# A change to a kernel

A Trainium2 kernel in Tile. Each change is traced through the code before it is run; then its result is given, and at the end why.

## The inputs

From the reference program:

~~~python
D_MODEL = 1024
BATCH = 1
SEQ = 256
DEPTH = 2
CTX_LEN = 256
GRID_W = 64
N_DIFF_HEADS = 4
DIFF_HEAD_DIM = 64
DIFF_V_DIM = 2 * DIFF_HEAD_DIM
DIFF_WIDTH = N_DIFF_HEADS * DIFF_V_DIM
ROPE_FREQS = DIFF_HEAD_DIM // 4
ROPE_THETA = 10000.0
Q_BLOCK = 128
POOL_WINDOWS = (2, 4, 8, 16)
N_POOL_GROUPS = len(POOL_WINDOWS)
POOL_GROUP_DIM = D_MODEL // 8
POOL_WIDTH = N_POOL_GROUPS * POOL_GROUP_DIM
MIX_WIDTH = DIFF_WIDTH + POOL_WIDTH
MIX_IN_WIDTH = 3 * DIFF_WIDTH + POOL_WIDTH
CONV_WIDTH = 31
CONV_CH = D_MODEL
D_FF = 2816
N_MOD = 9
N_EVEN = (DEPTH + 1) // 2
N_ODD = DEPTH // 2
ALPHA = (2.0 * DEPTH) ** 0.25
BETA = (8.0 * DEPTH) ** -0.25
FFN_HALF = 0.5
LN_EPS = 1e-5
kernel_name = 'hybrid_diffattn_pool_conformer_dit'
_first_inputs = setup_inputs
~~~

The reference program's inputs, by name, type and shape:

~~~text
x: float32 [1, 256, 1024]
c: float32 [1, 1024]
ctx: float32 [1, 256, 1024]
c_ctx: float32 [1024]
w_ada: float32 [2, 1024, 9216]
b_ada: float32 [2, 9216]
ln_g: float32 [2, 3, 1024]
ln_b: float32 [2, 3, 1024]
w_ffn_in: float32 [2, 2, 1024, 5632]
w_ffn_out: float32 [2, 2, 2816, 1024]
w_mix_in: float32 [1, 1024, 2048]
w_mix_out: float32 [1, 1024, 1024]
lam_q1: float32 [1, 64]
lam_k1: float32 [1, 64]
lam_q2: float32 [1, 64]
lam_k2: float32 [1, 64]
subln_g: float32 [1, 128]
w_pool: float32 [1, 4, 128, 128]
pool_scale: float32 [1, 512]
w_c1: float32 [1, 1024, 2048]
b_c1: float32 [1, 2048]
w_dw: float32 [1, 31, 1024]
b_dw: float32 [1, 1024]
conv_ln_g: float32 [1, 1024]
conv_ln_b: float32 [1, 1024]
w_c2: float32 [1, 1024, 1024]
b_c2: float32 [1, 1024]
~~~

## The kernel

This version passes the check below.

~~~python
import math
from contextlib import ExitStack
import concourse.bass as bass
import concourse.tile as tile
from concourse import mybir
from concourse.masks import make_identity
from concourse._compat import with_exitstack
F32 = mybir.dt.float32
F32R = mybir.dt.float32r
AF = mybir.ActivationFunctionType
ALU = mybir.AluOpType
AX = mybir.AxisListType
PSUM = bass.MemoryType.PSUM
P = 128
D = 1024
KT = D // P
SEQ = 256
DFF = 2816
NFF = DFF // P
NH = 4
DEPTH = 2
EPS = 1e-5
ALPHA = (2.0 * DEPTH) ** 0.25
TAPS = 31
HALO = TAPS // 2
WINS = (2, 4, 8, 16)
HOLD = 5
HP = 700
NSEL = 24
NADA = 3
DVE_CONV = 5
SHARE = 18
CO = {}
_n = 0
for _name, _w in (("c", 8), ("cc", 8), ("lng", 48), ("lnb", 48), ("cvg", 8), ("cvb", 8), ("bc1", 16), ("bdw", 8),
                  ("psc", 4), ("sub", 1), ("bad", 16)):
    CO[_name] = _n
    _n += _w
NCOL = _n
@with_exitstack
def body(ctx: ExitStack, tc: tile.TileContext, out, a):
    nc = tc.nc
    act, dve, pool, pe = nc.scalar, nc.vector, nc.gpsimd, nc.tensor
    const = ctx.enter_context(tc.tile_pool(name="const", bufs=1))
    rawp = ctx.enter_context(tc.tile_pool(name="rawp", bufs=3))
    wp = ctx.enter_context(tc.tile_pool(name="wp", bufs=6))
    tp = ctx.enter_context(tc.tile_pool(name="tp", bufs=2))
    colp = ctx.enter_context(tc.tile_pool(name="colp", bufs=1))
    rowp = ctx.enter_context(tc.tile_pool(name="rowp", bufs=1))
    mmp = ctx.enter_context(tc.tile_pool(name="mmp", bufs=5, space=PSUM))
    trp = ctx.enter_context(tc.tile_pool(name="trp", bufs=2, space=PSUM))
    adp = ctx.enter_context(tc.tile_pool(name="adp", bufs=1, space=PSUM))
    def mmt(name):
        return mmp.tile([P, 512], F32, tag="mm", name=name)
    def trt(name):
        return trp.tile([P, 512], F32, tag="tr", name=name)
    cols = const.tile([P, NCOL], F32, name="cols")
    nc.sync.dma_start(cols, a["cols"])
    ident = const.tile([P, P], F32, name="ident")
    make_identity(nc, ident)
    ones = const.tile([P, P], F32R, name="ones")
    dve.memset(ones.bitcast(F32), 1.0)
    SEL = const.tile([P, NSEL + P], F32R, name="SEL")
    dve.memset(SEL.bitcast(F32), 0.0)
    dve.memset(SEL.bitcast(F32)[:, NSEL:NSEL + 1], 1.0)
    mhalf = const.tile([P, 4], F32, name="mhalf")
    dve.memset(mhalf, -0.5)
    binit = const.tile([P, 512], F32, name="binit")
    pool.memset(binit, 0.0)
    def col(name, i=0, n=1):
        return cols[:, CO[name] + i: CO[name] + i + n]
    sc = const.tile([P, 16], F32, name="sc")
    act.activation(sc, col("c", 0, 16), AF.Silu)
    XH = const.tile([P, KT, 512], F32R, name="XH")
    XL = const.tile([P, KT, 512], F32R, name="XL")
    h = [const.tile([P, D], F32, name=f"h{t}") for t in range(2)]
    jobs = []
    loaded = []
    ready = []
    taken = [0]
    def w_add(src, widths):
        jobs.append((src, widths))
    def pump_load(n):
        while len(loaded) < min(n, len(jobs)):
            i = len(loaded)
            src, widths = jobs[i]
            tot = sum(widths)
            r = rawp.tile([P, 2048], F32, tag="raw", name=f"raw{i}")
            dst = r[:, :tot]
            if len(src.shape) == 3:
                dst = dst.rearrange("p (q f) -> p q f", q=src.shape[1])
            nc.sync.dma_start(dst, src)
            loaded.append(r)
    qmap = []
    alt = {}
    def spare(pool, q0, n, tag, **kw):
        for q in range(q0, q0 + n):
            alt[q] = lambda name: pool.tile([P, 1024], F32R, tag=tag or name[:2] + "x", name=name, **kw)
    def pump_split(n):
        while len(ready) < min(n, len(qmap)):
            q = len(ready)
            ji, off, w = qmap[q]
            pump_load(ji + 1)
            r = loaded[ji]
            wh, wl = (alt[q](f"{x}{q}") if q in alt else wp.tile([P, 1024], F32R, tag=x, name=f"{x}{q}") for x in ("wh", "wl"))
            act.copy(wh[:, :w], r[:, off:off + w])
            dve.tensor_tensor(wl[:, :w], r[:, off:off + w], wh[:, :w].bitcast(F32), ALU.subtract)
            ready.append((wh, wl))
    def wnext(ahead=5):
        q = taken[0]
        taken[0] += 1
        pump_load(qmap[q][0] + 3)
        pump_split(q + ahead)
        return ready[q]
    def add_ffn(l, i, T, parts):
        for ks in parts:
            for ff in range(ks[0], ks[1], 2):
                if T == 2 and ff == 0:
                    for hh in range(2):
                        w_add(a["wfl"][2 * l + i - 1, :, hh * 2048:(hh + 1) * 2048], (1024, 1024))
                elif T == 4:
                    for j in range(2):
                        w_add(a["wfi"][l, i, ff + j].rearrange("u p f -> p u f"), (1024, 1024))
                else:
                    for u in range(2):
                        w_add(a["wfi"][l, i, ff:ff + 2, u].rearrange("j p f -> p j f"), (1024, 1024))
            for n in range(2):
                for k0 in range(ks[0], ks[1], 4):
                    nk = min(4, ks[1] - k0)
                    w_add(a["wfo"][l, i, n, :, k0 * 512:(k0 + nk) * 512], (1024,) * (nk // 2))
    PARTS4 = ((0, 8), (8, 16), (16, 22))
    PARTS2 = ((0, 22),)
    add_ffn(0, 0, 4, PARTS4)
    for g in range(2):
        w_add(a["wu"][2 * g:2 * g + 2].rearrange("j p f -> p j f"), (1024, 1024))
    for hd in range(0, NH, 2):
        w_add(a["wqk"][0, hd:hd + 2].rearrange("j p f -> p j f"), (1024, 1024))
    w_add(a["wqk"][1, 0:2].rearrange("j p f -> p j f"), (1024, 1024))
    for hh in range(2):
        w_add(a["wv"][:, hh * 2048:(hh + 1) * 2048], (1024, 1024))
    w_add(a["wqk"][1, 2:4].rearrange("j p f -> p j f"), (1024, 1024))
    w_add(a["wpool"], (512,))
    for kk in (1, 0):
        for n in range(2):
            w_add(a["wmo"][n, :, kk * 2048:(kk + 1) * 2048], (1024, 1024))
    add_ffn(0, 1, 2, PARTS2)
    add_ffn(1, 0, 2, PARTS2)
    for hh in range(2):
        w_add(a["wcl"][:, hh * 2048:(hh + 1) * 2048], (1024, 1024))
    for j in range(2, 8):
        w_add(a["wc1"][j].rearrange("u p f -> p u f"), (1024, 1024))
    for n in range(2):
        for kk in range(2):
            w_add(a["wc2"][n, :, kk * 2048:(kk + 1) * 2048], (1024, 1024))
    add_ffn(1, 1, 2, PARTS2)
    for ji, (_, widths) in enumerate(jobs):
        off = 0
        for w in widths:
            qmap.append((ji, off, w))
            off += w
    def mm3(ps, lh, ll, rh, rl, first, last):
        pe.matmul(ps, lh, rh, start=first, stop=False)
        pe.matmul(ps, lh, rl, start=False, stop=False)
        pe.matmul(ps, ll, rh, start=False, stop=last)
    def split(dh, dl, src):
        act.copy(dh, src)
        dve.tensor_tensor(dl, src, dh.bitcast(F32), ALU.subtract)
    mcol = {}
    mrow = {}
    bg = []
    cur_ada = [None]
    vid, vrow = {}, {}
    def ada_jobs(l, v, streams, gate=None):
        if gate is None:
            for s in streams:
                vid[l, v, s] = len(vid)
        for ch in range(2):
            st = {}
            def load(q, ch=ch, st=st):
                adap = cur_ada[0]
                st["raw", q] = adap.tile([P, 1024], F32, tag="adaraw", name=f"ada{l}{v}{ch}{q}", bufs=NADA)
                nc.sync.dma_start(st["raw", q], a["wada"][l, v, ch, q // 2, :, (q % 2) * 1024:(q % 2 + 1) * 1024])
            def unit(q, ch=ch, st=st):
                if q == 0:
                    o = v * D + ch * 512
                    nc.sync.dma_start(binit[0:1, :], a["b_ada"][l:l + 1, o:o + 512])
                    for s in streams:
                        st[s] = cur_ada[0].tile([P, 512], F32, tag="acc", name=f"acc{l}{v}{ch}{s}")
                for s in streams:
                    for k in range(2):
                        kk = q * 2 + k
                        src = binit if kk == 0 else st[s]
                        dve.scalar_tensor_tensor(st[s], st["raw", q][:, k * 512:(k + 1) * 512],
                                                 sc[:, s * 8 + kk: s * 8 + kk + 1], src, ALU.mult, ALU.add)
            def parts(ch=ch, st=st):
                adap = cur_ada[0]
                for s in streams:
                    ah = adap.tile([P, 512], F32R, tag="ah", bufs=1, name=f"ah{l}{v}{ch}{s}")
                    al = adap.tile([P, 512], F32R, tag="al", bufs=1, name=f"al{l}{v}{ch}{s}")
                    act.copy(ah, st[s])
                    pool.tensor_tensor(al, st[s], ah.bitcast(F32), ALU.subtract)
                    st["hl", s] = ah, al
            def fin(ch=ch, st=st, parts=parts):
                parts()
                for s in streams:
                    ah, al = st["hl", s]
                    if gate is not None:
                        if ch == 0:
                            mrow[l, v, s] = (rowp if v == 5 else cur_ada[0]).tile([P, D], F32, tag=f"grow{s}", name=f"grow{l}{v}{s}", bufs=1)
                        ps = trt(f"adps{l}{v}{ch}{s}")
                        pe.matmul(ps, ones, ah, start=True, stop=False)
                        pe.matmul(ps, ones, al, start=False, stop=True)
                        act.mul(mrow[l, v, s][:, ch * 512:(ch + 1) * 512], ps, gate)
                    else:
                        if not vrow:
                            vrow["ps"] = adp.tile([P, 512], F32, tag="ad", name="vrows")
                        r = 2 * vid[l, v, s] + ch
                        sel = SEL[:, NSEL - r:NSEL - r + P]
                        pe.matmul(vrow["ps"], sel, ah, start=r == 0, stop=False)
                        pe.matmul(vrow["ps"], sel, al, start=False, stop=r == NSEL - 1)
            for q in range(4):
                bg.append((lambda load=load, q=q: load(q), lambda unit=unit, q=q: unit(q), len(streams)))
            bg.append((None, fin, 0))
    def vec_cols():
        assert 2 * len(vid) == NSEL
        rows = cur_ada[0].tile([NSEL, 512], F32, tag="acc", name="vrow_sb")
        act.copy(rows, vrow["ps"][0:NSEL, :])
        tr = trt("vrow_tr")[:, 0:4 * NSEL]
        for j in range(4):
            pe.transpose(tr[:, j * NSEL:(j + 1) * NSEL], rows[:, j * P:(j + 1) * P], ident[0:NSEL, 0:NSEL])
        mc = colp.tile([P, NSEL // 2, 2, 4], F32, name="mc")
        dve.tensor_copy(mc, tr.rearrange("p (j v c) -> p v c j", j=4, c=2))
        for key, i in vid.items():
            mcol[key] = mc[:, i].rearrange("p c j -> p (c j)")
    rate = [0.0, 0.0]
    def bg_one():
        for pre, _, _ in bg[:NADA]:
            if pre is not None and id(pre) not in done:
                done[id(pre)] = pre
                pre()
        bg.pop(0)[1]()
    done = {}
    def pace(n):
        rate[0], rate[1] = sum(w for _, _, w in bg) / n, 0.0
    def bgstep():
        rate[1] += rate[0]
        while bg and rate[1] >= bg[0][2]:
            rate[1] -= bg[0][2]
            bg_one()
    bst = {}
    def ln_part(key, i, n, src):
        if key not in bst:
            bst[key] = tp.tile([P, n, 6], F32, tag="bst", name=f"bst{key}")
        dve.bn_stats(bst[key][:, i, :], src)
    def ln_scale(key):
        mv = tp.tile([P, 2], F32, tag="mv", name=f"mv{key}")
        dve.bn_aggr(mv, bst[key])
        rs = tp.tile([P, 1], F32, tag="rs", name=f"rs{key}")
        pool.tensor_scalar(rs, mv[:, 1:2], EPS, None, ALU.add)
        last_pow[0] = pool.tensor_tensor(rs, rs, mhalf[:, 0:1], ALU.pow)
        return mv, rs
    def ln_norm(t, key):
        mv, rs = ln_scale(key)
        for n in range(2):
            sl = slice(n * 512, (n + 1) * 512)
            dve.tensor_scalar(h[t][:, sl], h[t][:, sl], mv[:, 0:1], rs, ALU.subtract, ALU.mult)
    xmp = [None, 1]
    def to_x(src_of, tok0, A, B, func, name):
        xm = xmp[0].tile([P, KT, P], F32, tag="xm", bufs=xmp[1], name="xm" + name)
        for half in range(2):
            tr = trt(f"tr{name}{half}")
            for j in range(4):
                k = half * 4 + j
                pe.transpose(tr[:, j * P:(j + 1) * P], src_of[:, k * P:(k + 1) * P], ident)
            for j in range(4):
                k = half * 4 + j
                if func == AF.Identity and j % 2 == 0:
                    dve.tensor_scalar(xm[:, k, :], tr[:, j * P:(j + 1) * P], A[:, k:k + 1], B[:, k:k + 1], ALU.mult, ALU.add)
                else:
                    act.activation(xm[:, k, :], tr[:, j * P:(j + 1) * P], func, bias=B[:, k:k + 1], scale=A[:, k:k + 1])
            sl = slice(half * 4, half * 4 + 4)
            split(XH[:, sl, tok0:tok0 + P], XL[:, sl, tok0:tok0 + P], xm[:, sl, :])
    def mod_cols(l, v, s, ln):
        li, i = ln
        sh, scl = mcol[l, v, s], mcol[l, v + 1, s]
        A = colp.tile([P, 8], F32, name=f"mA{l}{v}{s}")
        B = colp.tile([P, 8], F32, name=f"mB{l}{v}{s}")
        o = (li * 3 + i) * 8
        pool.tensor_scalar(B, scl, 1.0, None, ALU.add)
        pool.tensor_tensor(A, B, col("lng", o, 8), ALU.mult)
        pool.tensor_tensor(B, B, col("lnb", o, 8), ALU.mult)
        pool.tensor_tensor(B, B, sh, ALU.add)
        return A, B
    later = []
    last_pow = [None]
    def affine(t, l, i, eng):
        for j, key in enumerate(("ln_g", "ln_b")):
            row = rowp.tile([P, D], F32, tag="lnrow", name=f"{key}{l}{i}{t}")
            pool.dma_start(row, a[key][l, i].partition_broadcast(P))
            for n in range(2):
                sl = slice(n * 512, (n + 1) * 512)
                eng.tensor_tensor(h[t][:, sl], h[t][:, sl], row[:, sl], (ALU.mult, ALU.add)[j])
    def flush():
        with tc.issue_after(last_pow[0].ins):
            while later:
                later.pop(0)()
    def evac(ps, t, n, G, last, alpha, name, key=None):
        sl = slice(n * 512, (n + 1) * 512)
        tmp = tp.tile([P, 512], F32, tag="t2", bufs=3, name="ev" + name)
        dve.tensor_tensor(tmp, ps, G[:, sl], ALU.mult)
        if alpha != 1.0:
            dve.scalar_tensor_tensor(h[t][:, sl], h[t][:, sl], alpha, tmp, ALU.mult, ALU.add)
        else:
            (dve if last else pool).tensor_tensor(h[t][:, sl], h[t][:, sl], tmp, ALU.add)
        if key is not None:
            ln_part(key, n, 2, h[t][:, sl])
    def out_mm(ps, t, lh, ll, tok0, k, kk, w, first, last):
        wh, wl = w
        sl = slice(tok0 + t * P, tok0 + (t + 1) * P)
        ws = slice(kk * 512, (kk + 1) * 512)
        mm3(ps, lh[:, k, sl], ll[:, k, sl], wh[:, ws], wl[:, ws], first, last)
    def ffn(st, l, i, T, parts, gv, prep, finish, lead):
        nm = f"f{l}{i}"
        W = T * P
        gp = st.enter_context(tc.tile_pool(name="gp" + nm, bufs=1))
        xmp[:] = gp, 1
        nk = 8 if T == 4 else 16
        GH = gp.tile([P, nk, W], F32R, name="GH" + nm)
        GL = gp.tile([P, nk, W], F32R, name="GL" + nm)
        if T == 2 and (l, i) != (DEPTH - 1, 1):
            spare(gp, taken[0] + 66 - HOLD, 2, None, bufs=2)
        def gslice(q, n, sl):
            if q < nk:
                return GH[:, q:q + n, sl], GL[:, q:q + n, sl]
            sl = slice(SEQ + sl.start, SEQ + sl.stop)
            return XH[:, q - nk:q - nk + n, sl], XL[:, q - nk:q - nk + n, sl]
        def group(ps):
            wh, wl = wnext()
            for k in range(KT):
                mm3(ps, wh[:, k * P:(k + 1) * P], wl[:, k * P:(k + 1) * P], XH[:, k, 0:W], XL[:, k, 0:W],
                    k == 0, k == KT - 1)
            bgstep()
        def act_mul(gps, ups, g, n, name):
            sg = tp.tile([P, 512], F32, tag="t2", bufs=3, name="sg" + name)
            act.activation(sg, gps, AF.Silu)
            dve.tensor_tensor(sg, sg, ups, ALU.mult)
            split(*g, sg.rearrange("p (j w) -> p j w", j=n))
        for p0, p1 in parts:
            for ff in range(p0, p1, 2):
                q = ff - p0
                if T == 4:
                    for j in range(2):
                        gps, ups = mmt(f"g{nm}{ff}{j}"), mmt(f"u{nm}{ff}{j}")
                        group(gps)
                        group(ups)
                        act_mul(gps, ups, gslice(q + j, 1, slice(0, W)), 1, f"{nm}{ff}{j}")
                elif lead and ff == 0:
                    ws = [wnext() for _ in range(4)]
                    tr = None
                    for t in range(T):
                        ps = mmt(f"l{nm}{t}")
                        for k in range(KT):
                            out_mm(ps, t, XH, XL, 0, k, k % 2, ws[k // 2], k == 0, k == KT - 1)
                        sg = tp.tile([P, 512], F32, tag="t2", bufs=3, name=f"lsg{nm}{t}")
                        act.activation(sg[:, 0:256], ps[:, 0:256], AF.Silu)
                        dve.tensor_tensor(sg[:, 0:256], sg[:, 0:256], ps[:, 256:512], ALU.mult)
                        tr = trt(f"ltr{nm}{t}")
                        for j in range(2):
                            pe.transpose(tr[:, j * P:(j + 1) * P], sg[:, j * P:(j + 1) * P], ident)
                        ts = slice(t * P, (t + 1) * P)
                        split(GH[:, 0:2, ts], GL[:, 0:2, ts], tr[:, 0:256].rearrange("p (j t) -> p j t", j=2))
                    flush()
                else:
                    gps, ups = mmt(f"g{nm}{ff}"), mmt(f"u{nm}{ff}")
                    for ps in (gps, ups):
                        for j in range(2):
                            group(ps[:, j * W:(j + 1) * W])
                    act_mul(gps, ups, gslice(q, 2, slice(0, W)), 2, f"{nm}{ff}")
            final = p1 == NFF
            for n in range(2):
                if final and n == 1:
                    while bg:
                        bg_one()
                    prep()
                pss = [mmt(f"o{nm}{p0}{n}{t}") for t in range(T)]
                qs = list(range(p0, p1, 2))
                hold = []
                for qi, k0 in enumerate(qs):
                    hold.append((k0, wnext()))
                    bgstep()
                    if final and n == 1 and len(qs) - HOLD <= qi < len(qs) - 1:
                        continue
                    for t in range(T):
                        for kq, w in hold:
                            for kk in range(2):
                                gh, gl = gslice(kq + kk - p0, 1, slice(t * P, (t + 1) * P))
                                out_mm(pss[t], 0, gh, gl, 0, 0, kk, w, kq == p0 and kk == 0, kq == qs[-1] and kk == 1)
                        if qi == len(qs) - 1:
                            with tc.high_priority(HP if final else 0):
                                evac(pss[t], t, n, mrow[gv(t)], final and n == 1, ALPHA if p0 == 0 else 1.0,
                                     f"{nm}{p0}{n}{t}", f"{nm}{t}" if final else None)
                                if final and n == 1:
                                    finish(t)
                    hold = []
    with ExitStack() as st0:
        sp = st0.enter_context(tc.tile_pool(name="sp", bufs=1))
        xts = [sp.tile([P, KT, SEQ], F32, name=f"xt{s}") for s in range(2)]
        def load_x(ch):
            cs = slice(ch * 4, ch * 4 + 4)
            for s in range(2):
                nc.sync.dma_start(xts[s][:, cs, :], a["xT"][s].rearrange("p (k t) -> p k t", k=KT)[:, cs, :])
        c4 = sp.tile([P, 2, KT, 2], F32, name="c4")
        scv = sc.rearrange("p (s k) -> p s k", s=2)
        for ch in range(2):
            cs = slice(ch * 4, ch * 4 + 4)
            for v in range(2):
                ps = mmt(f"st{v}{ch}")
                for hh in range(2):
                    aw = sp.tile([P, 2048], F32, tag="aw", name=f"aw{v}{ch}{hh}", bufs=3)
                    nc.sync.dma_start(aw, a["wada"][0, v, ch, hh])
                    for kk in range(4):
                        k = hh * 4 + kk
                        pe.matmul(ps[0:2, :], scv[:, :, k], aw[:, kk * 512:(kk + 1) * 512], start=k == 0, stop=k == KT - 1)
                if v == 1:
                    load_x(ch)
                    if ch == 0:
                        pump_load(1)
                r2 = sp.tile([2, 512], F32, tag="r2", name=f"r2{v}{ch}", bufs=2)
                act.copy(r2, ps[0:2, :])
                tr = trt(f"sttr{v}{ch}")
                for j in range(4):
                    pe.transpose(tr[:, j * 2:(j + 1) * 2], r2[:, j * P:(j + 1) * P], ident[0:2, 0:2])
                dve.tensor_copy(c4[:, v, cs, :], tr[:, 0:8].rearrange("p (j s) -> p j s", s=2))
                for s in range(2):
                    m = c4[:, v, cs, s]
                    dve.tensor_tensor(m, m, col("bad", v * 8 + ch * 4, 4), ALU.add)
                    if v == 1:
                        dve.tensor_scalar(m, m, 1.0, None, ALU.add)
            for s in range(2):
                xt = xts[s]
                for k in range(ch * 4, ch * 4 + 4):
                    A, B = c4[:, 1, k, s:s + 1], c4[:, 0, k, s:s + 1]
                    if k % 2 == 0:
                        dve.tensor_scalar(xt[:, k, :], xt[:, k, :], A, B, ALU.mult, ALU.add)
                    else:
                        act.activation(xt[:, k, :], xt[:, k, :], AF.Identity, bias=B, scale=A)
                    if k % 2:
                        sl = slice(k - 1, k + 1)
                        split(XH[:, sl, s * SEQ:(s + 1) * SEQ], XL[:, sl, s * SEQ:(s + 1) * SEQ], xt[:, sl, :])
    AB = {}
    with ExitStack() as st1:
        hp = st1.enter_context(tc.tile_pool(name="hp", bufs=1))
        h += [hp.tile([P, D], F32, name=f"h{t}") for t in range(2, 4)]
        def load_rows(t):
            src = a["x"] if t < 2 else a["ctx"]
            nc.sync.dma_start(h[t], src[(t % 2) * P:(t % 2 + 1) * P, :])
        cur_ada[0] = st1.enter_context(tc.tile_pool(name="ada00", bufs=2))
        ada_jobs(0, 2, (0, 1), gate=0.5)
        for t in range(4):
            bg.append((None, lambda t=t: load_rows(t), 0))
        for v in (0, 1, 3, 4, 6, 7):
            ada_jobs(1, v, (0,))
        for v in (6, 7):
            ada_jobs(0, v, (0,))
        ada_jobs(0, 3, (0, 1))
        ada_jobs(0, 4, (0, 1))
        ada_jobs(0, 5, (0,), gate=1.0)
        def prep():
            vec_cols()
            AB[0, 1, 0] = mod_cols(0, 3, 0, (0, 0))
            AB[0, 1, 1] = mod_cols(0, 3, 1, (0, 0))
            AB[0, 2, 0] = mod_cols(0, 6, 0, (0, 1))
            AB[1, 0, 0] = mod_cols(1, 0, 0, (0, 2))
            AB[1, 1, 0] = mod_cols(1, 3, 0, (1, 0))
            AB[1, 2, 0] = mod_cols(1, 6, 0, (1, 1))
        def finish(t):
            ln_norm(t, f"f00{t}")
            A, B = AB[0, 1, t // 2]
            to_x(h[t], t * P, A, B, AF.Identity, f"a{t}")
            if t < 2:
                later.append(lambda: affine(t, 0, 0, pool))
        pace(62)
        ffn(st1, 0, 0, 4, PARTS4, lambda t: (0, 2, t // 2), prep, finish, False)
    h = h[:2]
    with ExitStack() as st2:
        mp = st2.enter_context(tc.tile_pool(name="mp", bufs=1))
        m2 = st2.enter_context(tc.tile_pool(name="m2", bufs=2))
        xmp[:] = m2, 2
        cosT = mp.tile([P, SEQ], F32, name="cosT")
        nc.sync.dma_start(cosT, a["cosT"])
        sinT = mp.tile([P, SEQ], F32, name="sinT")
        nc.sync.dma_start(sinT, a["sinT"])
        perm = mp.tile([P, P], F32, name="perm")
        nc.sync.dma_start(perm, a["perm"])
        INV = m2.tile([P, 4, SEQ], F32, tag="pt", bufs=4, name="INV")
        nc.sync.dma_start(INV, a["inv"].partition_broadcast(P))
        lq = m2.tile([P, 4, 64], F32, tag="rh", name="lq")
        nc.sync.dma_start(lq, a["lam"].partition_broadcast(P))
        lam = mp.tile([P, 4], F32, name="lam")
        dve.tensor_tensor(lq[:, 0:2, :], lq[:, 0:2, :], lq[:, 2:4, :], ALU.mult)
        dve.tensor_reduce(lam[:, 0:2], lq[:, 0:2, :], AX.X, ALU.add)
        act.activation(lam[:, 0:2], lam[:, 0:2], AF.Exp)
        dve.tensor_tensor(lam[:, 2:3], lam[:, 1:2], lam[:, 0:1], ALU.subtract)
        lam_init = 0.8 - 0.6 * math.exp(-0.3 * 0)
        dve.tensor_scalar(lam[:, 2:3], lam[:, 2:3], -lam_init, None, ALU.add)
        subg = mp.tile([P, 1], F32, name="subg")
        dve.tensor_scalar(subg, col("sub"), 1.0 - lam_init, None, ALU.mult)
        def proj(ps, tok0, tok1):
            wh, wl = wnext()
            for k in range(KT):
                mm3(ps, wh[:, k * P:(k + 1) * P], wl[:, k * P:(k + 1) * P], XH[:, k, tok0:tok1], XL[:, k, tok0:tok1],
                    k == 0, k == KT - 1)
        UP = m2.tile([P, 4, 272], F32, tag="pt", bufs=4, name="UP")
        SA = m2.tile([P, 4, 272], F32, tag="pt", bufs=4, name="SA")
        SB = m2.tile([P, 4, 272], F32, tag="pt", bufs=4, name="SB")
        pool.memset(UP, 0.0)
        for g in range(4):
            psu = mmt(f"u{g}")[:, 0:SEQ]
            proj(psu, 0, SEQ)
            act.copy(UP[:, g, 8:8 + SEQ], psu)
        pool.tensor_tensor(SA[:, :, 0:271], UP[:, :, 0:271], UP[:, :, 1:272], ALU.add)
        pool.tensor_tensor(SB[:, 1:4, 0:269], SA[:, 1:4, 0:269], SA[:, 1:4, 2:271], ALU.add)
        pool.tensor_tensor(SA[:, 2:4, 0:265], SB[:, 2:4, 0:265], SB[:, 2:4, 4:269], ALU.add)
        pool.tensor_tensor(SB[:, 3, 0:257], SA[:, 3, 0:257], SA[:, 3, 8:265], ALU.add)
        PH = mp.tile([P, 4, SEQ], F32R, name="PH")
        PL = mp.tile([P, 4, SEQ], F32R, name="PL")
        for g, win in enumerate(WINS):
            src = (SA, SB)[g % 2]
            o = 8 - win // 2
            pool.tensor_tensor(INV[:, g, :], src[:, g, o:o + SEQ], INV[:, g, :], ALU.mult)
            pool.tensor_tensor(INV[:, g, :], INV[:, g, :], UP[:, g, 8:8 + SEQ], ALU.subtract)
        pool.tensor_copy(PH, INV)
        pool.tensor_tensor(PL, INV, PH.bitcast(F32), ALU.subtract)
        def rope(ps, dh, dl, scale, name):
            rh = m2.tile([P, SEQ], F32, tag="rh", name="rh" + name)
            act.copy(rh, ps)
            rot = trt("rot" + name)[:, 0:SEQ]
            pe.matmul(rot, perm, rh, start=True, stop=True)
            t1 = m2.tile([P, SEQ], F32, tag="rt1", bufs=1, name="rt1" + name)
            dve.tensor_tensor(t1, rh, cosT, ALU.mult)
            t2 = m2.tile([P, SEQ], F32, tag="rt2", bufs=1, name="rt2" + name)
            dve.tensor_tensor(t2, rot, sinT, ALU.mult)
            dve.tensor_tensor(t1, t1, t2, ALU.add)
            act.activation(dh, t1, AF.Copy, scale=scale)
            if scale == 1.0:
                dve.tensor_tensor(dl, t1, dh.bitcast(F32), ALU.subtract)
            else:
                dve.scalar_tensor_tensor(dl, t1, scale, dh.bitcast(F32), ALU.mult, ALU.subtract)
        Q, K, PT, R1 = {}, {}, {}, {}
        def do_q(hd):
            Q[hd] = [mp.tile([P, SEQ], F32R, name=f"{g}{hd}") for g in ("qh", "ql")]
            psq = mmt(f"q{hd}")[:, 0:SEQ]
            proj(psq, 0, SEQ)
            rope(psq, *Q[hd], 0.125, f"q{hd}")
        def do_k(hd):
            KH, KL = K[hd] = [m2.tile([P, 512], F32R, tag=g, name=f"{g}{hd}") for g in ("kh", "kl")]
            psk = mmt(f"k{hd}")
            proj(psk, 0, 2 * SEQ)
            rope(psk[:, 0:SEQ], KH[:, 0:SEQ], KL[:, 0:SEQ], 1.0, f"k{hd}")
            split(KH[:, SEQ:], KL[:, SEQ:], psk[:, SEQ:])
        VH = mp.tile([P, 4, 512], F32R, name="VH")
        VL = mp.tile([P, 4, 512], F32R, name="VL")
        def do_v():
            pss = [mmt(f"v{t}") for t in range(4)]
            for q in range(4):
                w = wnext()
                for t in range(4):
                    for kk in range(2):
                        k = q * 2 + kk
                        out_mm(pss[t], t, XH, XL, 0, k, kk, w, k == 0, k == KT - 1)
            for t in range(4):
                split(VH[:, t, :], VL[:, t, :], pss[t])
        def attend(hd):
            (QH, QL), (KH, KL) = Q[hd], K[hd]
            pth, ptl = PT[hd] = [m2.tile([P, 4, SEQ], F32R, tag="pt", bufs=4, name=f"{g}{hd}") for g in ("pth", "ptl")]
            r1 = R1[hd] = mp.tile([P, 2], F32, name=f"r1{hd}")
            for qt in range(2):
                nm = f"{hd}{qt}"
                qs = slice(qt * P, (qt + 1) * P)
                e = m2.tile([P, 2, 512], F32, tag="xm", name="e" + nm)
                mx = m2.tile([P, 2], F32, tag="mx", name="mx" + nm)
                sm = m2.tile([P, 2], F32, tag="sm", name="sm" + nm)
                for m in range(2):
                    ps = mmt(f"s{nm}{m}")
                    ds = slice(m * 64, (m + 1) * 64)
                    mm3(ps, QH[ds, qs], QL[ds, qs], KH[ds, :], KL[ds, :], True, True)
                    dve.tensor_reduce(mx[:, m:m + 1], ps, AX.X, ALU.max, negate=True)
                    act.activation(e[:, m, :], ps, AF.Exp, bias=mx[:, m:m + 1], accum_out=sm[:, m:m + 1])
                c2 = m2.tile([P, 1], F32, tag="c2", name="c2" + nm)
                dve.reciprocal(c2, sm[:, 1:2])
                dve.reciprocal(r1[:, qt:qt + 1], sm[:, 0:1])
                dve.scalar_tensor_tensor(c2, c2, sm[:, 0:1], lam[:, 2:3], ALU.mult, ALU.mult)
                dve.scalar_tensor_tensor(e[:, 0, :], e[:, 1, :], c2, e[:, 0, :], ALU.mult, ALU.add)
                tr = trt("ptr" + nm)
                for kt in range(4):
                    pe.transpose(tr[:, kt * P:(kt + 1) * P], e[:, 0, kt * P:(kt + 1) * P], ident)
                split(pth[:, :, qs], ptl[:, :, qs], tr.rearrange("p (k q) -> p k q", k=4))
        def attend_out(hd):
            pth, ptl = PT[hd]
            r1 = R1[hd]
            po = mmt(f"po{hd}")[:, 0:SEQ]
            hs = slice(hd * P, (hd + 1) * P)
            for kt in range(4):
                mm3(po, VH[:, kt, hs], VL[:, kt, hs], pth[:, kt, :], ptl[:, kt, :], kt == 0, kt == 3)
            oT = m2.tile([P, SEQ], F32, tag="oT", bufs=1, name=f"oT{hd}")
            act.copy(oT, po)
            tr = trt(f"otr{hd}")[:, 0:SEQ]
            ss = m2.tile([P, 2], F32, tag="ss", name=f"ss{hd}")
            on = m2.tile([P, 2, P], F32, tag="on", bufs=1, name=f"on{hd}")
            for qt in range(2):
                qs = slice(qt * P, (qt + 1) * P)
                pe.transpose(tr[:, qs], oT[:, qs], ident)
            for qt in range(2):
                act.activation(on[:, qt, :], tr[:, qt * P:(qt + 1) * P], AF.Square, scale=r1[:, qt:qt + 1],
                               accum_out=ss[:, qt:qt + 1])
            pool.tensor_scalar(ss, ss, 1.0 / P, EPS, ALU.mult, ALU.add)
            pool.tensor_tensor(ss, ss, mhalf[:, 0:2], ALU.pow)
            for qt in range(2):
                dve.tensor_scalar(on[:, qt, :], tr[:, qt * P:(qt + 1) * P], ss[:, qt:qt + 1], r1[:, qt:qt + 1],
                                  ALU.mult, ALU.mult)
            tb = trt(f"otb{hd}")[:, 0:SEQ]
            for qt in range(2):
                pe.transpose(tb[:, qt * P:(qt + 1) * P], on[:, qt, :], ident)
            y = m2.tile([P, SEQ], F32, tag="y", name=f"y{hd}")
            act.activation(y, tb, AF.Copy, scale=subg)
            split(XH[:, hd, SEQ:2 * SEQ], XL[:, hd, SEQ:2 * SEQ], y)
        for hd in range(NH):
            do_q(hd)
        do_k(0)
        do_k(1)
        attend(0)
        do_v()
        attend(1)
        do_k(2)
        do_k(3)
        attend_out(0)
        attend(2)
        wh, wl = wnext()
        for g in range(4):
            pg = mmt(f"pg{g}")[:, 0:SEQ]
            gs = slice(g * P, (g + 1) * P)
            mm3(pg, wh[:, gs], wl[:, gs], PH[:, g, :], PL[:, g, :], True, True)
            y = m2.tile([P, SEQ], F32, tag="y", name=f"yp{g}")
            act.activation(y, pg, AF.Copy, scale=col("psc", g))
            split(XH[:, 4 + g, SEQ:2 * SEQ], XL[:, 4 + g, SEQ:2 * SEQ], y)
        attend_out(1)
        attend(3)
        attend_out(2)
        attend_out(3)
        flush()
        spare(m2, taken[0] + 4, 2, "pt", bufs=4)
        pss = {(n, t): mmt(f"mo{n}{t}") for n in range(2) for t in range(2)}
        for kk0 in (4, 0):
            ws = [wnext() for _ in range(4)]
            for t in range(2):
                for n in range(2):
                    for q in range(2):
                        for kk in range(2):
                            k = kk0 + q * 2 + kk
                            out_mm(pss[n, t], t, XH, XL, SEQ, k, kk, ws[2 * n + q], k == 4, k == 3)
                    if kk0 == 0:
                        with tc.high_priority(HP):
                            evac(pss[n, t], t, n, mrow[0, 5, 0], True, ALPHA, f"m{n}{t}", f"m0{t}")
                if kk0 == 0:
                    with tc.high_priority(HP):
                        ln_norm(t, f"m0{t}")
                        A, B = AB[0, 2, 0]
                        to_x(h[t], t * P, A, B, AF.Identity, f"b{t}")
                    later.append(lambda t=t: affine(t, 0, 1, pool))
    def sub_ffn(l, i, gates, ln, nxt):
        with ExitStack() as st:
            cur_ada[0] = st.enter_context(tc.tile_pool(name=f"ada{l}{i}", bufs=2))
            for (gl, gv, f) in gates:
                ada_jobs(gl, gv, (0,), gate=f)
            if nxt is None:
                lnr = [cur_ada[0].tile([P, D], F32, name=f"lnr{j}", bufs=1) for j in range(2)]
                for j, key in enumerate(("ln_g", "ln_b")):
                    nc.sync.dma_start(lnr[j], a[key][ln].partition_broadcast(P))
            def finish(t):
                if nxt is not None:
                    ln_norm(t, f"f{l}{i}{t}")
                    A, B = AB[nxt]
                    to_x(h[t], t * P, A, B, AF.Identity, f"{l}{i}{t}")
                    later.append(lambda: affine(t, *ln, pool))
                else:
                    mv, rs = ln_scale(f"f{l}{i}{t}")
                    for n in range(2):
                        sl = slice(n * 512, (n + 1) * 512)
                        dve.scalar_tensor_tensor(h[t][:, sl], h[t][:, sl], mv[:, 0:1], lnr[0][:, sl], ALU.subtract, ALU.mult)
                    for n in range(2):
                        sl = slice(n * 512, (n + 1) * 512)
                        dve.scalar_tensor_tensor(h[t][:, sl], h[t][:, sl], rs, lnr[1][:, sl], ALU.mult, ALU.add)
                        nc.sync.dma_start(out[0, t * P:(t + 1) * P, sl], h[t][:, sl])
            pace(56)
            ffn(st, l, i, 2, PARTS2, lambda t: (l, 2 if i == 0 else 8, 0), lambda: None, finish, True)
    sub_ffn(0, 1, [(0, 8, 0.5)], (0, 2), (1, 0, 0))
    sub_ffn(1, 0, [(1, 2, 0.5), (1, 5, 1.0)], (1, 0), (1, 1, 0))
    with ExitStack() as st3:
        cp = st3.enter_context(tc.tile_pool(name="cp", bufs=1))
        c2 = st3.enter_context(tc.tile_pool(name="c2", bufs=2))
        xmp[:] = c2, 2
        bcr = cp.tile([P, D], F32, name="bcr")
        nc.sync.dma_start(bcr, a["b_c2"][0].partition_broadcast(P))
        G = mrow[1, 5, 0]
        pool.tensor_tensor(bcr, bcr, G, ALU.mult)
        pool.tensor_scalar(bcr, bcr, 1.0 / ALPHA, None, ALU.mult)
        wd = cp.tile([P, 8 * TAPS], F32, name="wd")
        nc.sync.dma_start(wd, a["wdw"])
        warm = cp.tile([P, 1], F32, name="warm")
        zp = cp.tile([P, KT, SEQ + 2 * HALO], F32, name="zp")
        pool.memset(zp, 0.0)
        cv = cp.tile([P, KT, SEQ], F32, name="cv")
        taps = []
        sgi = [None]
        def glu(j, aps, gps, t0=0, n=SEQ):
            sg = tp.tile([P, 512], F32, tag="t2", bufs=3, name=f"csg{j}{t0}")
            sgi[0] = act.activation(sg[:, 0:n], gps, AF.Sigmoid, bias=col("bc1", 8 + j))
            dve.scalar_tensor_tensor(zp[:, j, HALO + t0:HALO + t0 + n], aps, col("bc1", j), sg[:, 0:n], ALU.add, ALU.mult)
        def dve_tap(j, tap):
            o = j * TAPS + tap
            if tap == 0:
                dve.tensor_scalar(cv[:, j, :], zp[:, j, 0:SEQ], wd[:, o:o + 1], col("bdw", j), ALU.mult, ALU.add)
            else:
                dve.scalar_tensor_tensor(cv[:, j, :], zp[:, j, tap:tap + SEQ], wd[:, o:o + 1], cv[:, j, :], ALU.mult, ALU.add)
        def tapstep(n):
            for _ in range(n):
                if taps:
                    dve_tap(*taps.pop(0))
        cvt = {}
        def back(j):
            half = j // 4
            for t in range(2):
                if (t, half) not in cvt:
                    cvt[t, half] = mmt(f"cvt{t}{half}")
                pe.transpose(cvt[t, half][:, (j % 4) * P:(j % 4 + 1) * P], cv[:, j, t * P:(t + 1) * P], ident)
                if j == 3:
                    ln_part(f"c{t}", 0, 5, cvt[t, 0])
                elif j > 3:
                    ln_part(f"c{t}", j - 3, 5, cvt[t, 1][:, (j % 4) * P:(j % 4 + 1) * P])
        ws = [wnext() for _ in range(4)]
        for t in range(2):
            ps = mmt(f"cl{t}")
            for k in range(KT):
                out_mm(ps, t, XH, XL, 0, k, k % 2, ws[k // 2], k == 0, k == KT - 1)
            ag = tp.tile([P, 512], F32, tag="t2", bufs=3, name=f"ag{t}")
            act.copy(ag, ps)
            tr = trt(f"cltr{t}")
            for j in range(4):
                pe.transpose(tr[:, j * P:(j + 1) * P], ag[:, j * P:(j + 1) * P], ident)
            for j in range(2):
                glu(j, tr[:, j * P:(j + 1) * P], tr[:, (2 + j) * P:(3 + j) * P], t * P, P)
        taps += [(j, tap) for j in range(2) for tap in range(TAPS)]
        for j in range(2, 8):
            ps = mmt(f"c1{j}")
            for u in range(2):
                wh, wl = wnext()
                for k in range(KT):
                    mm3(ps[:, u * SEQ:(u + 1) * SEQ], wh[:, k * P:(k + 1) * P], wl[:, k * P:(k + 1) * P],
                        XH[:, k, 0:SEQ], XL[:, k, 0:SEQ], k == 0, k == KT - 1)
                tapstep(4)
            glu(j, ps[:, 0:SEQ], ps[:, SEQ:])
            if j < DVE_CONV:
                taps += [(j, tap) for tap in range(SHARE if j == DVE_CONV - 1 else TAPS)]
        with tc.issue_after(sgi[0].ins):
            act.activation(warm, mhalf[:, 0:1], AF.Silu)
        flush()
        for t in range(2):
            later.append(lambda t=t: pool.tensor_tensor(h[t], h[t], bcr, ALU.add))
        flush()
        tapstep(len(taps))
        for j in range(3):
            back(j)
        pcs = {}
        for j in [DVE_CONV - 1] + list(range(DVE_CONV, 8)):
            pc = trt(f"pc{j}")[:, 0:SEQ]
            t0 = SHARE if j < DVE_CONV else 0
            for tap in range(t0, TAPS):
                dg = c2.tile([P, P], F32, tag="dg", name=f"dg{j}{tap}", bufs=8)
                o = j * TAPS + tap
                act.activation(dg, ident, AF.Copy, scale=wd[:, o:o + 1])
                pe.matmul(pc, dg, zp[:, j, tap:tap + SEQ], start=tap == t0, stop=tap == TAPS - 1)
            if j < DVE_CONV:
                part = c2.tile([P, SEQ], F32, name="part", bufs=1)
                act.copy(part, pc)
            else:
                act.activation(cv[:, j, :], pc, AF.Identity, bias=col("bdw", j))
                if j < 7:
                    back(j)
        back(3)
        back(7)
        dve.tensor_tensor(cv[:, DVE_CONV - 1, :], cv[:, DVE_CONV - 1, :], part, ALU.add)
        back(DVE_CONV - 1)
        rb = mmt("rb")
        for t in range(2):
            mv, rs = ln_scale(f"c{t}")
            mr = c2.tile([P, 1], F32, tag="mr", name=f"mr{t}")
            dve.tensor_scalar(mr, mv[:, 0:1], rs, -1.0, ALU.mult, ALU.mult)
            for i, v in enumerate((rs, mr)):
                dgr = c2.tile([P, P], F32, tag="dgr", name=f"dgr{t}{i}")
                dve.tensor_scalar(dgr, ident, v, None, ALU.mult)
                pe.matmul(rb[:, i * SEQ + t * P:i * SEQ + (t + 1) * P], ones.bitcast(F32), dgr, start=True, stop=True)
        for j in range(8):
            dve.tensor_tensor(cv[:, j, :], cv[:, j, :], rb[:, 0:SEQ], ALU.mult)
            dve.tensor_tensor(cv[:, j, :], cv[:, j, :], rb[:, SEQ:], ALU.add)
            act.activation(cv[:, j, :], cv[:, j, :], AF.Silu, bias=col("cvb", j), scale=col("cvg", j))
            if j % 2:
                sl = slice(j - 1, j + 1)
                split(XH[:, sl, SEQ:2 * SEQ], XL[:, sl, SEQ:2 * SEQ], cv[:, sl, :])
        spare(c2, taken[0] + 4, 4, None, bufs=4)
        for n in range(2):
            pss = [mmt(f"c2{n}{t}") for t in range(2)]
            ws = [wnext() for _ in range(4)]
            for t, k in [(t, 2 * q + kk) for q in range(4) for t in range(2) for kk in range(2)] if n == 0 else \
                    [(t, k) for t in range(2) for k in range(KT)]:
                out_mm(pss[t], t, XH, XL, SEQ, k, k % 2, ws[k // 2], k == 0, k == KT - 1)
                if k < KT - 1:
                    continue
                with tc.high_priority(HP):
                    evac(pss[t], t, n, G, True, ALPHA, f"c2{n}{t}", f"d{t}")
                    if n == 1:
                        ln_norm(t, f"d{t}")
                        A, B = AB[1, 2, 0]
                        to_x(h[t], t * P, A, B, AF.Identity, f"d{t}")
                if n == 1:
                    later.append(lambda t=t: affine(t, 1, 1, pool))
    sub_ffn(1, 1, [(1, 8, 0.5)], (1, 2), None)
def _layout(i):
    import numpy as np
    f = lambda v: np.asarray(v)
    ar = np.ascontiguousarray
    L = DEPTH
    o = {}
    def vec(v):
        return f(v).reshape(-1, P).T
    b_ada = f(i["b_ada"])
    o["cols"] = ar(np.concatenate([
        vec(i["c"]), vec(i["c_ctx"]), vec(i["ln_g"]), vec(i["ln_b"]), vec(i["conv_ln_g"]), vec(i["conv_ln_b"]),
        vec(i["b_c1"]), vec(i["b_dw"]), vec(i["pool_scale"]), vec(i["subln_g"]), vec(b_ada[0, :2 * D])], axis=1))
    o["wdw"] = ar(f(i["w_dw"])[0].reshape(TAPS, 8, P).transpose(2, 1, 0).reshape(P, 8 * TAPS))
    x, ctx = f(i["x"])[0], f(i["ctx"])[0]
    o["x"], o["ctx"] = ar(x), ar(ctx)
    o["xT"] = ar(np.stack([v.reshape(SEQ, KT, P).transpose(2, 1, 0).reshape(P, KT * SEQ) for v in (x, ctx)]))
    o["wada"] = ar(f(i["w_ada"]).reshape(L, 2, 4, P, 9, 2, 512).transpose(0, 4, 5, 1, 3, 2, 6).reshape(L, 9, 2, 2, P, 2048))
    o["b_ada"] = ar(b_ada)
    o["ln_g"], o["ln_b"] = ar(f(i["ln_g"])), ar(f(i["ln_b"]))
    o["wfi"] = ar(f(i["w_ffn_in"]).reshape(L, 2, KT, P, 2, NFF, P).transpose(0, 1, 5, 4, 3, 2, 6).reshape(L, 2, NFF, 2, P, 1024))
    wl = f(i["w_ffn_in"]).reshape(4, KT, P, 2, NFF, P)[1:, :, :, :, 0:2]
    o["wfl"] = ar(wl.transpose(0, 2, 1, 3, 4, 5).reshape(3, P, KT * 512))
    o["wfo"] = ar(f(i["w_ffn_out"]).reshape(L, 2, NFF, P, 2, 512).transpose(0, 1, 4, 3, 2, 5).reshape(L, 2, 2, P, NFF * 512))
    wm = f(i["w_mix_in"])[0]
    o["wv"] = ar(wm[:, 1024:1536].reshape(KT, P, 512).transpose(1, 0, 2).reshape(P, KT * 512))
    o["wqk"] = ar(wm[:, 0:1024].reshape(KT, P, 2, NH, P).transpose(2, 3, 1, 0, 4).reshape(2, NH, P, 1024))
    o["wu"] = ar(wm[:, 1536:].reshape(KT, P, 4, P).transpose(2, 1, 0, 3).reshape(4, P, 1024))
    o["wpool"] = ar(f(i["w_pool"])[0].transpose(1, 0, 2).reshape(P, 512))
    for nm, key in (("wmo", "w_mix_out"), ("wc2", "w_c2")):
        o[nm] = ar(f(i[key])[0].reshape(KT, P, 2, 512).transpose(2, 1, 0, 3).reshape(2, P, KT * 512))
    o["wcl"] = ar(f(i["w_c1"])[0].reshape(KT, P, 2, KT * P)[:, :, :, 0:2 * P].transpose(1, 0, 2, 3).reshape(P, KT * 512))
    c1 = f(i["w_c1"])[0].reshape(KT, P, 2, 8, P).transpose(3, 2, 1, 0, 4).reshape(8, 2, P, 1024)
    o["wc1"] = ar(c1)
    o["b_c2"] = ar(f(i["b_c2"]))
    o["lam"] = ar(np.stack([f(i["lam_" + k])[0] for k in ("q1", "q2", "k1", "k2")]))
    f4 = np.float32
    pos = np.arange(SEQ)
    inv = (f4(10000.0) ** (-np.arange(16, dtype=f4) / f4(16))).astype(f4)
    ang = np.stack([(pos // 64).astype(f4)[:, None] * inv, (pos % 64).astype(f4)[:, None] * inv], 1)
    tab = lambda v: ar(np.broadcast_to(v.astype(f4).transpose(1, 2, 0)[None, :, None], (2, 2, 2, 16, SEQ)).reshape(P, SEQ))
    o["cosT"], o["sinT"] = tab(np.cos(ang)), tab(np.sin(ang))
    perm = np.zeros((P, P), f4)
    for m in range(P):
        if m % 32 < 16:
            perm[m + 16, m] = -1.0
        else:
            perm[m - 16, m] = 1.0
    o["perm"] = perm
    cnt = np.stack([np.clip(pos - w // 2 + w, 0, SEQ) - np.clip(pos - w // 2, 0, SEQ) for w in WINS])
    o["inv"] = (1.0 / cnt).astype(f4)
    return o
def kernel(**inputs):
    import concourse.bacc as _bacc
    from concourse.bass_utils import run_bass_kernel_spmd as _run
    nc = _bacc.Bacc("TRN2", target_bir_lowering=False, num_devices=1)
    arrays, args = {}, {}
    for name, v in _layout(inputs).items():
        arrays[f"in_{name}"] = v
        args[name] = nc.dram_tensor(f"in_{name}", v.shape, mybir.dt.from_np(v.dtype), kind="ExternalInput").ap()
    out = nc.dram_tensor("out_0_dram", (1, SEQ, D), F32, kind="ExternalOutput").ap()
    with tile.TileContext(nc) as tc:
        body(tc, out, args)
    r = _run(nc, [arrays], core_ids=[0])
    return r.results[0]["out_0_dram"]
~~~

## The check

Each version is built for the chip and then run in the instruction-level simulator with its race detector on. The run must end, and the outputs must be finite and agree with the reference within bounds. A version can fail by a data race, a semaphore race, a deadlock, NaN or inf, wrong values, a read of memory that it has not written, or a refusal by the build. The simulator fills memory that was never written with NaN and refuses most reads of bytes that still belong to an earlier tile. Tile gives a tile its slot at its first write; tiles of one tag take their slots in the order in which the code first writes them, while other ready work may be reordered; a deadlock over slots is found when the kernel is built.

## Change 1, to the kernel above

~~~diff
--- before.py
+++ after.py
@@ -300,8 +300,8 @@
             for n in range(2):
                 sl = slice(n * 512, (n + 1) * 512)
                 eng.tensor_tensor(h[t][:, sl], h[t][:, sl], row[:, sl], (ALU.mult, ALU.add)[j])
-    def flush():
-        with tc.issue_after(last_pow[0].ins):
+    def flush(after=None):
+        with tc.issue_after((after or last_pow[0]).ins):
             while later:
                 later.pop(0)()
     def evac(ps, t, n, G, last, alpha, name, key=None):
@@ -411,6 +411,18 @@
                 nc.sync.dma_start(xts[s][:, cs, :], a["xT"][s].rearrange("p (k t) -> p k t", k=KT)[:, cs, :])
         c4 = sp.tile([P, 2, KT, 2], F32, name="c4")
         scv = sc.rearrange("p (s k) -> p s k", s=2)
+        def first_mod(ch):
+            for s in range(2):
+                xt = xts[s]
+                for k in range(ch * 4, ch * 4 + 4):
+                    A, B = c4[:, 1, k, s:s + 1], c4[:, 0, k, s:s + 1]
+                    if k % 2 == 0:
+                        dve.tensor_scalar(xt[:, k, :], xt[:, k, :], A, B, ALU.mult, ALU.add)
+                    else:
+                        act.activation(xt[:, k, :], xt[:, k, :], AF.Identity, bias=B, scale=A)
+                    if k % 2:
+                        sl = slice(k - 1, k + 1)
+                        split(XH[:, sl, s * SEQ:(s + 1) * SEQ], XL[:, sl, s * SEQ:(s + 1) * SEQ], xt[:, sl, :])
         for ch in range(2):
             cs = slice(ch * 4, ch * 4 + 4)
             for v in range(2):
@@ -418,13 +430,14 @@
                 for hh in range(2):
                     aw = sp.tile([P, 2048], F32, tag="aw", name=f"aw{v}{ch}{hh}", bufs=3)
                     nc.sync.dma_start(aw, a["wada"][0, v, ch, hh])
+                    if (ch, v, hh) == (1, 0, 1):
+                        load_x(0)
                     for kk in range(4):
                         k = hh * 4 + kk
                         pe.matmul(ps[0:2, :], scv[:, :, k], aw[:, kk * 512:(kk + 1) * 512], start=k == 0, stop=k == KT - 1)
-                if v == 1:
-                    load_x(ch)
-                    if ch == 0:
-                        pump_load(1)
+                if (ch, v) == (1, 1):
+                    pump_load(1)
+                    load_x(1)
                 r2 = sp.tile([2, 512], F32, tag="r2", name=f"r2{v}{ch}", bufs=2)
                 act.copy(r2, ps[0:2, :])
                 tr = trt(f"sttr{v}{ch}")
@@ -436,17 +449,8 @@
                     dve.tensor_tensor(m, m, col("bad", v * 8 + ch * 4, 4), ALU.add)
                     if v == 1:
                         dve.tensor_scalar(m, m, 1.0, None, ALU.add)
-            for s in range(2):
-                xt = xts[s]
-                for k in range(ch * 4, ch * 4 + 4):
-                    A, B = c4[:, 1, k, s:s + 1], c4[:, 0, k, s:s + 1]
-                    if k % 2 == 0:
-                        dve.tensor_scalar(xt[:, k, :], xt[:, k, :], A, B, ALU.mult, ALU.add)
-                    else:
-                        act.activation(xt[:, k, :], xt[:, k, :], AF.Identity, bias=B, scale=A)
-                    if k % 2:
-                        sl = slice(k - 1, k + 1)
-                        split(XH[:, sl, s * SEQ:(s + 1) * SEQ], XL[:, sl, s * SEQ:(s + 1) * SEQ], xt[:, sl, :])
+                if ch == 1:
+                    first_mod(v)
     AB = {}
     with ExitStack() as st1:
         hp = st1.enter_context(tc.tile_pool(name="hp", bufs=1))
@@ -530,7 +534,7 @@
             pool.tensor_tensor(INV[:, g, :], src[:, g, o:o + SEQ], INV[:, g, :], ALU.mult)
             pool.tensor_tensor(INV[:, g, :], INV[:, g, :], UP[:, g, 8:8 + SEQ], ALU.subtract)
         pool.tensor_copy(PH, INV)
-        pool.tensor_tensor(PL, INV, PH.bitcast(F32), ALU.subtract)
+        pooled = pool.tensor_tensor(PL, INV, PH.bitcast(F32), ALU.subtract)
         def rope(ps, dh, dl, scale, name):
             rh = m2.tile([P, SEQ], F32, tag="rh", name="rh" + name)
             act.copy(rh, ps)
@@ -647,7 +651,7 @@
         attend(3)
         attend_out(2)
         attend_out(3)
-        flush()
+        flush(pooled)
         spare(m2, taken[0] + 4, 2, "pt", bufs=4)
         pss = {(n, t): mmt(f"mo{n}{t}") for n in range(2) for t in range(2)}
         for kk0 in (4, 0):
~~~

### Trace

1. The hunks in order.
- `flush(after=None)` now calls `tc.issue_after((after or last_pow[0]).ins)`. This touches the ordering edges of the queued `affine` work (`h[t]`, tag "lnrow").
- New `first_mod(ch)` holds the old modulation block. It touches `xts`, `c4`, `XH`, `XL`.
- `load_x(0)` moves to trip (ch, v, hh) = (1, 0, 1), on the sync queue.
- At (1, 1), `pump_load(1)` and then `load_x(1)` replace the old `load_x(ch)` and `pump_load(1)`.
- The old block is removed, and `if ch == 1: first_mod(v)` sits at 16 spaces, inside `for v`.
- `pooled = pool.tensor_tensor(PL, ...)` keeps a handle. `flush(pooled)` follows `attend_out(3)`.

2. Does `first_mod` still cover every chunk? Trips run (0,0), (0,1), (1,0), (1,1).
- At ch = 0 nothing is modulated.
- At (1,0) the call is `first_mod(0)`: k = 0..3 for s = 0 and 1.
- At (1,1) the call is `first_mod(1)`: k = 4..7 for both s.
- The split fires at k = 1, 3, 5, 7 with `slice(k - 1, k + 1)`, giving 0:2, 2:4, 4:6, 6:8.
- With `s * SEQ:(s + 1) * SEQ`, all of `XH[:, 0:8, 0:512]` and `XL` are written before `ffn` reads them. Coverage is complete.

3. Is `c4` written before it is read?
- `first_mod(0)` reads `c4[:, 1, 0..3, s]` and `c4[:, 0, 0..3, s]`.
- `c4[:, 0, 0:4, :]` comes from trip (0,0), through `dve.tensor_copy(c4[:, v, cs, :], ...)` and the add of `col("bad", v * 8 + ch * 4, 4)`.
- `c4[:, 1, 0:4, :]` comes from trip (0,1), which also adds 1.0. Both trips lie before (1,0).
- `first_mod(1)` reads k = 4..7. Half v = 0 was written in (1,0). Half v = 1 was written in (1,1), before the call, because the call stands after the `for s` loop with its +1.0.
- The argument `v` doubles as a chunk number, which looks like a mix-up, yet it takes the values 0 and 1 exactly when those chunks are ready. The text order in the loop settles it.

4. Is `xts` loaded before it is modulated?
- `load_x(0)` writes `xts[s][:, 0:4, :]` for both s at (1,0,1). `first_mod(0)` comes at the end of that v trip.
- `load_x(1)` writes 4:8 at (1,1), ahead of `first_mod(1)`.
- Each load is called once: the tuple (1,0,1) is met once, and the test `(ch, v) == (1, 1)` stands outside the `hh` loop.
- The DMA-to-engine dependency is between accesses of one tile, so Tile emits the wait. Each in-place `xt[:, k, :]` operation, and then the split reading `xt[:, sl, :]`, is tracked likewise.

5. Can the sync queue or the "aw" slots wedge? There are eight "aw" tiles in 3 slots.
- Tiles 0..2 go straight in. Tile 5, which is (1,0,1), needs the matmuls on tile 2, which is (0,1,0).
- `load_x(0)` follows tile 5 and writes tiles that have no earlier user. Tiles 6 and 7 need the matmuls of tiles 3 and 4.
- Those matmuls need `sc`, "aw" and an "mm" slot. Only four `st` tiles exist against 5 "mm" slots, so no matmul waits on `first_mod`.
- `pump_load(1)` writes `raw0`, first of 3 slots. No cycle arises.

6. Can ACT or DVE be held in a circle by the earlier `first_mod(0)`?
- On ACT its activations stand after the `r2` copy of (1,0) and before the one of (1,1).
- They wait on `load_x(0)`, which step 5 shows to depend only on matmuls of ch = 0.
- The `r2` tag has 2 buffers. The third tile, at (1,0), waits for the transposes of (0,0). The "tr" tag has 2 banks. `sttr` of (1,0) waits for the `tensor_copy` of (0,0). All of these precede `first_mod(0)`.
- The fourth `sttr`, at (1,1), waits for the copy of (0,1), also earlier. The chain runs forward.

7. Does closing `sp` hand bytes over too soon?
- Later pools (`hp`, `ada00`, `gpf00`) can take the bytes of `xts` and "aw". The last readers of `xts` are the splits of `first_mod(1)`, still inside `with ExitStack() as st0`.
- A tile's release depends on all its accessors, so a later DMA into those bytes waits. `raw0` is in `rawp`, a separate open pool.
- No tile shape or count grew, so no space sum is due.

8. Are the operands legal? `dve.tensor_scalar(xt, xt, A, B, ...)` takes two `[P, 1]` F32 pointer scalars. The Trainium skill's Vector engine page asks that two such scalars share a dtype, which they do, and every operand starts at partition 0, so no two SBUF inputs begin in different quadrants. The activation with `bias=B, scale=A` is textually unchanged.

9. Is `.ins` a valid attribute of `pooled`? `last_pow[0] = pool.tensor_tensor(...)` is the same kind of return, and `.ins` is read from it at every other flush. The other calls, `flush()`, pass None and fall back to `last_pow[0]`, set by `ln_scale` long before. How the handle behaves under `or` is not printed; an ordinary object is true.

10. Does the edge to `pooled` make a cycle?
- The queue at this flush holds `affine(t, 0, 0, pool)` for t = 0, 1. Here `t` is a parameter of `finish`, so each closure has its own value.
- The edge adds: these Pool instructions come after `pooled`. `pooled` needs `INV`, `PH`, `PL`, `UP`, `SA`, `SB`, which rest on the four `wu` projections and the `a["inv"]` load.
- None of these touch `h` or "lnrow", and all are traced before the flush. No path leads from `affine` back to `pooled`.
- The "pt" slots: `INV` is freed by `pooled`, and `pth`/`ptl` take over its slots and those of `UP`, `SA` and `SB`. `affine` is not in that chain.

11. "lnrow" has no `bufs` of its own, so the pool's 1 holds.
- On Pool, row `ln_g` for t = 0 is loaded, two multiplies read it, then `ln_b` needs the slot after those multiplies, then two adds, and so on for t = 1.
- This is a forward chain of four rows. The code order of first writes is the same as before the change.

12. Does replacing the `last_pow` edge lose an ordering that data relied on?
- The edge is NoSync and orders Pool only. `affine` writes `h[t]`, whose earlier users are the DVE normalisation and the PE transposes of `to_x`; these are tile accesses that get semaphores.
- The later reader, `evac` of `m0`, scales `h[t]` by ALPHA and is traced after the flush. Its `tc.high_priority(HP)` changes order among ready work but not this read-after-write dependency.
- The old target, the pow of `f003`, was traced before `pooled`, so the new edge targets a later instruction. The Pool steps of `attend_out` (`ss` pow) may fall before or after `affine`; they share no bytes.
- The Trainium skill's GPSIMD page warns that successive Pool instructions do not order different cores. The elementwise `affine` steps keep to the same partitions throughout, and the row's DMA arrival is waited on.

13. Weighing. No step left a fault open. The riskiest new access is `first_mod(0)` at (1,0) reading `c4[:, 1, 0..3]` and `xts[..., 0:4]`. It is closed by trip (0,1) having written the former and by `if (ch, v, hh) == (1, 0, 1): load_x(0)` writing the latter earlier in the same trip. Arithmetic on each element is unchanged, so values should match. The forecast is a pass; the remaining doubt lies in a slot order that the scheduler finds at build.

Verdict before the run: it passes the check (chance of passing: 93 in 100).

### Result

The version passed the check.

## Why change 1 passed

A near version read memory that it had not written, or went out of bounds:

~~~text
RuntimeError: Attempt to read data for sbuf tensor xt0_107 (id: 17) accessed memory that's uninitialized
~~~

From that version to this one:

~~~diff
--- before.py
+++ after.py
@@ -412,4 +412,16 @@
         c4 = sp.tile([P, 2, KT, 2], F32, name="c4")
         scv = sc.rearrange("p (s k) -> p s k", s=2)
+        def first_mod(ch):
+            for s in range(2):
+                xt = xts[s]
+                for k in range(ch * 4, ch * 4 + 4):
+                    A, B = c4[:, 1, k, s:s + 1], c4[:, 0, k, s:s + 1]
+                    if k % 2 == 0:
+                        dve.tensor_scalar(xt[:, k, :], xt[:, k, :], A, B, ALU.mult, ALU.add)
+                    else:
+                        act.activation(xt[:, k, :], xt[:, k, :], AF.Identity, bias=B, scale=A)
+                    if k % 2:
+                        sl = slice(k - 1, k + 1)
+                        split(XH[:, sl, s * SEQ:(s + 1) * SEQ], XL[:, sl, s * SEQ:(s + 1) * SEQ], xt[:, sl, :])
         for ch in range(2):
             cs = slice(ch * 4, ch * 4 + 4)
@@ -438,15 +450,6 @@
                     if v == 1:
                         dve.tensor_scalar(m, m, 1.0, None, ALU.add)
-            for s in range(2):
-                xt = xts[s]
-                for k in range(ch * 4, ch * 4 + 4):
-                    A, B = c4[:, 1, k, s:s + 1], c4[:, 0, k, s:s + 1]
-                    if k % 2 == 0:
-                        dve.tensor_scalar(xt[:, k, :], xt[:, k, :], A, B, ALU.mult, ALU.add)
-                    else:
-                        act.activation(xt[:, k, :], xt[:, k, :], AF.Identity, bias=B, scale=A)
-                    if k % 2:
-                        sl = slice(k - 1, k + 1)
-                        split(XH[:, sl, s * SEQ:(s + 1) * SEQ], XL[:, sl, s * SEQ:(s + 1) * SEQ], xt[:, sl, :])
+                if ch == 1:
+                    first_mod(v)
     AB = {}
     with ExitStack() as st1:
~~~

In the passing version `load_x(0)` is issued only at `(ch, v, hh) == (1, 0, 1)`, so the place that could most easily have broken is the modulation of chunk 0, which reads `xts` in place.

The line that keeps it right is `if ch == 1:` with `first_mod(v)`. Nothing is modulated while ch is 0. At trip (1,0) `first_mod(0)` reads `xt[:, 0..3, :]`, loaded earlier in the same trip. At (1,1) `first_mod(1)` reads 4..7, loaded by `load_x(1)` in that trip. The `c4` columns it needs come from (0,0) and (0,1) for chunk 0, and from (1,0) and (1,1) for chunk 1.

The near version differs only in keeping the old block, which the removed lines show running at the end of every `ch` trip. With the late load, its ch = 0 pass read `xts[0][:, 0, :]`, first by `dve.tensor_scalar(xt[:, k, :], xt[:, k, :], A, B, ...)`, before any load of it had been traced.

The message names `xt0_107` as uninitialized. That the first reader was this k = 0 instruction is likely, since the message names no instruction. The deciding rule is the check's: a version fails by a read of memory that it has not written.

The trace in hindsight. The forecast was right. Steps 2 and 4 decided it: they pair each `first_mod` call with the `load_x` call that precedes it in the same trip, and step 3 does so for `c4`. 

The pass settles, for build and simulation, the doubt left in step 13 about a slot order found at build, the `or` on the handle in step 9, and the cycle question over `pooled` in step 10. It settles nothing about the chip.

To carry over. When a load is moved later inside a loop, check on each trip that every in-place use of the loaded tile has moved behind it, and that the loop index reused as a chunk number names a chunk already loaded and with its coefficients written.
